# A change to a kernel

A Trainium2 kernel in Tile. Each change is traced through the code before it is run; then its result is given, and at the end why.

## The inputs

From the reference program:

~~~python
D_MODEL = 1024
BATCH = 1
SEQ = 1024
DEPTH = 1
N_META = 16
HEAD_DIM = 64
MIX_WIDTH = D_MODEL
W_A = MIX_WIDTH // 2
W_B = MIX_WIDTH - W_A
N_HEADS_A = W_A // HEAD_DIM
N_HEADS_B = W_B // HEAD_DIM
CONV_A_WIDTH = 3
CONV_B_WIDTH = 31
IN_PROJ_WIDTH = 3 * W_A + 2 * W_B
D_FF = ((8 * D_MODEL // 3 + 255) // 256) * 256
RMS_EPS = 1e-6
LN_EPS = 1e-5
kernel_name = "hybrid_shortconv_conformer_block"
_drawn_inputs = setup_inputs
def setup_inputs(seed: int = 0) -> dict:
    key = jax.random.key(seed)
    ks = jax.random.split(key, 20)
    f32 = jnp.float32
    def nrm(k, shape, scale):
        return jax.random.normal(k, shape, f32) * scale
    def gain(k, n):
        return jnp.ones((DEPTH, n), f32) + 0.05 * jax.random.normal(k, (DEPTH, n), f32)
    return {
        "x": jax.random.normal(ks[0], (BATCH, SEQ, D_MODEL), f32),
        "meta_tokens": nrm(ks[1], (N_META, D_MODEL), 1.0),
        "pre_mix_norm": gain(ks[2], D_MODEL),
        "w_in": nrm(ks[3], (DEPTH, D_MODEL, IN_PROJ_WIDTH), D_MODEL ** -0.5),
        "conv_a_w": nrm(ks[4], (DEPTH, CONV_A_WIDTH, W_A), CONV_A_WIDTH ** -0.5),
        "conv_b_w": nrm(ks[5], (DEPTH, CONV_B_WIDTH, W_B), CONV_B_WIDTH ** -0.5),
        "conv_b_bias": nrm(ks[6], (DEPTH, W_B), 0.02),
        "ln_b_gain": gain(ks[7], W_B),
        "ln_b_bias": nrm(ks[8], (DEPTH, W_B), 0.02),
        "w_out": nrm(ks[9], (DEPTH, MIX_WIDTH, D_MODEL), MIX_WIDTH ** -0.5),
        "post_mix_norm": gain(ks[10], D_MODEL),
        "pre_ffn_norm": gain(ks[11], D_MODEL),
        "w_gate": nrm(ks[12], (DEPTH, D_MODEL, D_FF), D_MODEL ** -0.5),
        "w_up": nrm(ks[13], (DEPTH, D_MODEL, D_FF), D_MODEL ** -0.5),
        "w_down": nrm(ks[14], (DEPTH, D_FF, D_MODEL), D_FF ** -0.5),
        "post_ffn_norm": gain(ks[15], D_MODEL),
    }
def setup_inputs(seed=0):
    import zlib
    import numpy as np
    out = dict(_drawn_inputs(seed))
    spreads = {}
    factors = {'conv_b_bias': 3.372, 'ln_b_bias': 6.503}
    for name, (base, spread) in spreads.items():
        noise = np.random.default_rng([zlib.crc32(name.encode()), seed]).standard_normal(out[name].shape)
        drawn = base * np.exp(spread * noise) if base else spread * noise
        out[name] = __import__('jax').numpy.asarray(drawn.astype(out[name].dtype))
    for name, factor in factors.items():
        out[name] = (out[name] * factor).astype(out[name].dtype)
    return out
~~~

## The kernel

This version passes the check below. Parts that the changes do not touch are left out, as marked.

~~~python
from contextlib import ExitStack
import concourse.bass as bass
import concourse.tile as tile
from concourse import mybir
from concourse.masks import make_identity
from concourse._compat import with_exitstack
F32 = mybir.dt.float32
F32R = mybir.dt.float32r
AF = mybir.ActivationFunctionType
ALU = mybir.AluOpType
PSUM = bass.MemoryType.PSUM
P = 128
D = 1024
SEQ = 1024
META = 16
PAD = 4
TT = PAD + META + SEQ
T3 = TT // 3
CA = 3
CB = 31
TC = SEQ + CA - 1
C3 = TC // 3
G0 = CB - 1 - META - PAD
DFF = 2816
KD = D // P
NF = DFF // P
NP = NF // 2
HALF = SEQ // 2
RMS_EPS = 1e-6
LN_EPS = 1e-5
RSCALE = -0.5
HEAD = (1, 8, 8, 8)
O_CA = 0
O_CB = O_CA + 4 * CA
O_CBB = O_CB + 4 * CB
O_LG = O_CBB + 4
O_LB = O_LG + 4
NPAR = O_LB + 4
LINE = 16
FILL = 104
NE = CB // 2 + 1
def lines(n):
    return -(-n // LINE) * LINE
@with_exitstack
def hybrid_block(ctx: ExitStack, tc: tile.TileContext, xT, x, w_first, w_in, w_out, w_gate, w_up, w_down, par, g_post, g_ffn, g_out, out):
    nc = tc.nc
    const = ctx.enter_context(tc.tile_pool(name="const", bufs=1))
    dram = ctx.enter_context(tc.tile_pool(name="dram", bufs=1, space=bass.MemoryType.DRAM))
    edge = ctx.enter_context(tc.tile_pool(name="edge", bufs=1, side="right"))
    edge.tile([P, 120], F32, name="edge")
    wp = ctx.enter_context(tc.tile_pool(name="wp", bufs=3))
    sm = ctx.enter_context(tc.tile_pool(name="sm", bufs=2))
    tp = ctx.enter_context(tc.tile_pool(name="tp", bufs=5))
    fill = ctx.enter_context(tc.tile_pool(name="fill", bufs=1))
    fill.tile([P, FILL], F32, name="fill")
    bp = ctx.enter_context(tc.tile_pool(name="bp", bufs=2))
    xs_ = ExitStack()
    xa = xs_.enter_context(tc.tile_pool(name="xa", bufs=8))
    p1 = ExitStack()
    gp = p1.enter_context(tc.tile_pool(name="gp", bufs=4))
    ct = p1.enter_context(tc.tile_pool(name="ct", bufs=2))
    fs = ExitStack()
    fp = fs.enter_context(tc.tile_pool(name="fp", bufs=1, side="right"))
    pa = ExitStack()
    aux = pa.enter_context(tc.tile_pool(name="aux", bufs=2, space=PSUM))
    px = ExitStack()
    ps1 = px.enter_context(tc.tile_pool(name="ps1", bufs=2, space=PSUM))
    order_ = ExitStack()
    order_.enter_context(tc.manual_schedule())
    ident = const.tile([P, P], F32, name="ident")
    ones = const.tile([P, P], F32R, name="ones")
    of = ones.bitcast(F32)
    nc.vector.memset(of, 1.0 / 512.0)
    pw = aux.tile([P, 512], F32, tag="a", name="warm")
    for n in (P,) * 7 + (P // 2,):
        nc.tensor.matmul(pw[:, :n], of, of[:, :n], start=True, stop=True)
    par_ = const.tile([P, lines(NPAR)], F32, name="pr")
    pr = par_[:, :NPAR]
    wsum = const.tile([P, 4, NE], F32, name="wsum")
    def big(name, dt=F32R, pool=None):
        return (pool or xg).tile([P, 4 * HALF], dt, tag="x", name=name)
    def row(pool, tag, name, n, dt=F32, **k):
        return pool.tile([P, n], dt, tag=tag, name=name, **k)
    def blocks(t):
        return t[:, : 4 * HALF].rearrange("p (a b) -> p a b", a=4)
    def mm3(o, lh, ll, rh, rl, start, stop, again=False):
        nc.tensor.matmul(o, lh, rh, start=start, stop=False, skip_group_check=again)
        nc.tensor.matmul(o, lh, rl, start=False, stop=False, skip_group_check=again)
        nc.tensor.matmul(o, ll, rh, start=False, stop=stop, skip_group_check=again)
# ... lines 90 to 92 left out
    def table(f):
        nc.scalar.activation(eps[:, 2:3], eps[:, 0:1], f)
    def rsqrt_n(ss, inv_n, e, n, name):
        v, s, t, r = (sm.tile([P, 16], F32, tag=c, name=f"{c}_{name}")[:, :n] for c in ("v", "s", "tt", "r"))
        at = eps[:, 0:1] if e == RMS_EPS else eps[:, 1:2]
        nc.scalar.activation(s, ss, AF.Abs_reciprocal_sqrt, scale=inv_n, bias=at)
        nc.vector.tensor_scalar(v, ss, inv_n, e, op0=ALU.mult, op1=ALU.add)
        nc.vector.tensor_tensor(t, s, s, op=ALU.mult)
        nc.vector.tensor_tensor(t, t, v, op=ALU.mult)
        nc.vector.scalar_tensor_tensor(r, t, 3.0, s, op0=ALU.subtract, op1=ALU.mult)
        return r
    xhb = [xa.tile([P, 2 * TT], F32R, tag="x", name=f"xh{j}").rearrange("p (a b) -> p a b", a=2) for j in range(4)]
    xlb = [xa.tile([P, 2 * TT], F32R, tag="x", name=f"xl{j}").rearrange("p (a b) -> p a b", a=2) for j in range(4)]
    xh = [xhb[k // 2][:, k % 2, :] for k in range(KD)]
    xl = [xlb[k // 2][:, k % 2, :] for k in range(KD)]
    UNITS = [(c, a) for a in range(1, 4) for c in "gv"] + [(c, a) for a in range(4) for c in "chb"]
    BASE = {"b": 0, "c": 4, "h": 8, "v": 12, "g": 16}
    raw_w, split_w = {}, {}
    def load_unit(u, cuts=(slice(0, D),)):
        ws = raw_w[u] = wp.tile([P, D], F32, tag="ws", name=f"ws_{u[0]}{u[1]}")
        for c in cuts:
            nc.sync.dma_start(ws[:, c], w_in[BASE[u[0]] + u[1]][:, c])
    def split_unit(u, eng=None):
        wh, wl = (wp.tile([P, D], F32R, tag=t, name=f"{t}_{u[0]}{u[1]}") for t in ("wh", "wl"))
        nc.scalar.copy(wh, raw_w[u])
        (eng or nc.gpsimd).tensor_tensor(wl, raw_w[u], wh.bitcast(F32), op=ALU.subtract)
        split_w[u] = [t.rearrange("p (k c) -> p k c", k=KD) for t in (wh, wl)]
    wu = {}
    def load_o(k):
        raw_w["o", k] = wp.tile([P, D], F32, tag="ws", name=f"ws_o{k}")
        nc.sync.dma_start(raw_w["o", k], w_out[k])
    def split_o(k, eng=None):
        if k in (3, 4):
            wu[k] = [held[k - 3][:, q, :] for q in range(2)]
        else:
            wu[k] = [wp.tile([P, D], F32R, tag=t, name=f"{t}_o{k}") for t in ("wh", "wl")]
        nc.scalar.copy(wu[k][0], raw_w["o", k])
        (eng or nc.vector).tensor_tensor(wu[k][1], raw_w["o", k], wu[k][0].bitcast(F32), op=ALU.subtract)
    def third(j):
        return slice(max(j * T3 - PAD, 0), (j + 1) * T3 - PAD)
    def load_x(k, cuts=(slice(None),)):
        t = row(gp, "g", f"xs{k}", G0 + TT)[:, G0 + PAD :] if k in (5, 6) else row(tp, "t", f"xs{k}", TT)[:, PAD:]
        for c in cuts:
            nc.sync.dma_start(t[:, c], xT[k][:, c])
        return t
    sa = [row(gp, "g", f"sa{j}", G0 + TT)[:, G0 + PAD :] for j in range(2)]
    def round_x(k, c=slice(None)):
        nc.scalar.activation(xh[k][:, PAD:][:, c], xs[k][:, c], AF.Copy, scale=mix[:, k : k + 1])
    def rest_x(k, c=slice(None)):
        nc.vector.scalar_tensor_tensor(xl[k][:, PAD:][:, c], xs[k][:, c], mix[:, k : k + 1], xh[k][:, PAD:][:, c].bitcast(F32), op0=ALU.mult, op1=ALU.subtract)
    def square_x(k):
        nc.scalar.activation(sa[k] if k < 2 else xs[k], xs[k], AF.Square)
    def add_x(k):
        nc.vector.tensor_tensor(sa[k % 2], sa[k % 2], xs[k], op=ALU.add)
    xs = {}
    FIRST = [("g", 0), ("v", 0), ("g", 1)]
    NU = len(FIRST) * P
    CUTS = [(0, 1), (1, 2), (2, 3), (3, 5), (5, 8)]
    raw_f = [bp.tile([P, 2 * SEQ], F32, tag="x", name=f"wf{i}") for i in range(2)]
    mix = raw_f[0][:, :KD]
    fh, fl = (fp.tile([P, KD * NU], F32R, tag=t, name=t) for t in ("fh", "fl"))
    for i, u in enumerate(FIRST):
        split_w[u] = [t.rearrange("p (k c) -> p k c", k=KD)[:, :, i * P : (i + 1) * P] for t in (fh, fl)]
    def first_raw(i):
        k0, k1 = CUTS[i]
        o = KD + k0 * NU if k0 < 5 else 0
        return raw_f[k0 // 5][:, o : o + (k1 - k0) * NU]
    def load_first(i, eng=None):
        k0, k1 = CUTS[i]
        if i:
            (eng or nc.sync).dma_start(first_raw(i), w_first[:, KD + k0 * NU : KD + k1 * NU])
        else:
            (eng or nc.sync).dma_start(raw_f[0][:, : KD + NU], w_first[:, : KD + NU])
    def split_first(i, lo=True, hi=True, eng=None):
        c = slice(CUTS[i][0] * NU, CUTS[i][1] * NU)
        if hi:
            (eng or nc.scalar.copy)(fh[:, c], first_raw(i))
        if lo:
            nc.vector.tensor_tensor(fl[:, c], first_raw(i), fh[:, c].bitcast(F32), op=ALU.subtract)
# ... lines 172 to 221 left out
    def mm_k(p, w, k, t0, n, parts):
        for j in range(parts) if isinstance(parts, int) else parts:
            ts_ = slice(t0 + j * n, t0 + (j + 1) * n)
            mm3(p[:, j, :n], w[0][:, k], w[1][:, k], xh[k][:, ts_], xl[k][:, ts_], k == 0, k == KD - 1)
    pu = {(c, 0): ps1.tile([P, 3, 512], F32, tag="p", name=f"p_{c}0") for c in "gv"}
    pg1 = aux.tile([P, 512], F32, tag="a", name="p_g1a")
    def mm_first(u, k, parts=(0, 1, 2)):
        p = pg1.rearrange("p (a b) -> p a b", a=1) if u == FIRST[2] else pu[u]
        mm_k(p, split_w[u], k, 0, T3, (0,) if u == FIRST[2] else parts)
# ... lines 231 to 243 left out
    def three(t):
        return t.rearrange("p (a b) -> p a b", a=3)
# ... lines 246 to 256 left out
    def root_x():
        ss = pu["v", 1] = ps1.tile([P, 3, 512], F32, tag="p", name="p_v1")
# ... lines 259 to 274 left out
    def gate(a):
        sg[a] = row(tp, "t", f"sg{a}", TT)
        if a == 1:
            nc.vector.tensor_tensor(sg[a][:, :T3], pg1[:, :T3], rB[:, :T3], op=ALU.mult)
        j = a == 1
        nc.vector.tensor_tensor(three(sg[a])[:, j:], pu["g", a][:, j:, :T3], rB3[:, j:], op=ALU.mult)
        nc.scalar.activation(sg[a], sg[a], AF.Sigmoid)
        nc.gpsimd.tensor_tensor(sg[a], sg[a], rB, op=ALU.mult)
    def new_g(a):
        eo = row(gp, "g", f"g{a}", G0 + TT).rearrange("p (r n) -> p r n", r=2)
        nc.gpsimd.memset(eo[:, :, : G0 // 2], 0.0)
        gpad[a] = eo[:, 0], eo[:, 1]
        return eo[:, :, G0 // 2 :]
    def value(a):
        o3 = new_g(a)
        n = T3 // 2
        for i in range(3):
            nc.vector.tensor_tensor(o3[:, :, i * n : (i + 1) * n], pu["v", a][:, i, :T3].rearrange("p (n r) -> p r n", r=2), three(sg[a])[:, i].rearrange("p (n r) -> p r n", r=2), op=ALU.mult)
    zt = [bp.tile([P, 2, SEQ], F32, tag="x", name=f"z{a}") for a in range(2)]
# ... lines 294 to 296 left out
    def halves_of(a):
        return z[a][:, :HALF], z[a][:, HALF:]
    def conv_head(a, between=None):
        if HEAD[a] > 1:
            ze, zo = halves_of(a)
            o = gpad[a][1]
            nc.scalar.activation(zo, o[:, :HALF], AF.Identity, scale=wc(a, 0), bias=pr[:, O_CBB + a : O_CBB + a + 1])
            for i in range(1, HEAD[a]):
                t = ct.tile([P, HALF], F32, tag="ct", name=f"ct{a}{i}")
                nc.scalar.activation(t, o[:, i : i + HALF], AF.Copy, scale=wc(a, i))
                nc.gpsimd.tensor_tensor(zo, zo, t, op=ALU.add)
                if between and i == 4:
                    between()
    dd = {}
    def differences(a):
        e, o = gpad[a]
        dd[a] = ct.tile([P, (G0 + TT) // 2], F32, tag="d", name=f"d{a}")
        nc.gpsimd.tensor_tensor(dd[a], e, o, op=ALU.subtract)
        nc.gpsimd.tensor_tensor(e[:, 1:], e[:, 1:], o[:, :-1], op=ALU.subtract)
    def taps(src, w, first, n, init, acc, out):
        for i in range(first, n):
            nc.vector.scalar_tensor_tensor(out if i == n - 1 else acc, src[:, i : i + HALF], w(i), init if i == first else acc, op0=ALU.mult, op1=ALU.add)
            yield
    def by_turns(*gens):
        gens = list(gens)
        while gens:
            for g in gens[:]:
                if next(g, None) is None and g.gi_frame is None:
                    gens.remove(g)
                else:
                    yield
    def conv(a):
        e, o = gpad[a]
        ze, zo = halves_of(a)
        both = aux.tile([P, 512], F32, tag="a", name=f"ac{a}")
        if HEAD[a] > 1:
            nc.scalar.copy(both, zo)
        else:
            nc.scalar.activation(both, o[:, :HALF], AF.Identity, scale=wc(a, 0), bias=pr[:, O_CBB + a : O_CBB + a + 1])
        yield from taps(o, lambda i: wc(a, i), HEAD[a], NE, both, both, both)
        ae = aux.tile([P, 512], F32, tag="a", name=f"ae{a}")
        yield from by_turns(taps(dd[a], lambda i: wb(a, 2 * i), 0, NE, both, ae, ze), taps(e[:, 1:], lambda i: wb(a, 2 * i + 1), 0, NE - 1, both, both, zo))
    def all_taps():
        for a in range(4):
            yield from conv(a)
    conv_taps = all_taps()
    def tap(n):
        for i in range(n):
            next(conv_taps, None)
    yh, yl = [None] * 8, [None] * 8
    T0 = PAD + META
    rC = r2[:, T0 - CA + 1 :]
    rS = rB[:, T0:]
    cs, cv = {}, {}
    wa = lambda a, j: pr[:, O_CA + a * CA + j : O_CA + a * CA + j + 1]
    side_of = lambda a: nc.vector if a == 3 else nc.gpsimd
    def after_c(a):
        cs[a] = row(tp, "t", f"cs{a}", TT)[:, :TC]
        nc.scalar.copy(three(cs[a]), pu["c", a][:, :, :C3])
        side_of(a).tensor_tensor(cs[a], cs[a], rC, op=ALU.mult)
    def after_h(a):
        nc.vector.tensor_tensor(three(cs[a]), pu["h", a][:, :, :C3], three(cs[a]), op=ALU.mult)
        cv[a] = row(tp, "t", f"cv{a}", TT)[:, :SEQ]
        nc.scalar.activation(cv[a], cs[a][:, 0:SEQ], AF.Copy, scale=wa(a, 0))
        for j in range(1, CA):
            u = row(tp, "t", f"u{a}{j}", TT)[:, :SEQ]
            nc.scalar.activation(u, cs[a][:, j : j + SEQ], AF.Copy, scale=wa(a, j))
            side_of(a).tensor_tensor(cv[a], cv[a], u, op=ALU.add)
        side_of(a).tensor_tensor(cv[a], cv[a], rS, op=ALU.mult)
    def after_b(a):
        yh[a], yl[a] = (yap.tile([P, SEQ], F32R, tag="y", name=f"y{c}{a}") for c in "hl")
        for q in range(2):
            s = slice(q * HALF, (q + 1) * HALF)
            nc.vector.tensor_tensor(cv[a][:, s], pu["b", a][:, q, :], cv[a][:, s], op=ALU.mult)
        nc.scalar.copy(yh[a], cv[a])
        if a < 3:
            tap(3)
            rest_y(a)
    def rest_y(a):
        nc.vector.tensor_tensor(yl[a], cv[a], yh[a].bitcast(F32), op=ALU.subtract)
    after = {"g": gate, "v": value, "c": after_c, "h": after_h, "b": after_b}
    GEO = {"g": (0, T3, 3), "v": (0, T3, 3), "c": (T0 - CA + 1, C3, 3), "h": (T0 - CA + 1, C3, 3), "b": (T0, HALF, 2)}
    LN = [(hf, a) for hf in range(2) for a in range(4)]
    hs_ = [slice(hf * HALF, (hf + 1) * HALF) for hf in range(2)]
    ln = {}
    def add_up(srcs, mids, outs):
        for q in range(3):
            for hf in range(2):
                nc.vector.tensor_tensor(outs[hf] if q == 2 else mids[hf], srcs(hf, 0) if q == 0 else mids[hf], srcs(hf, q + 1), op=ALU.add)
    def two_parts(ts, hs, ls):
        for t, h, l in zip(ts, hs, ls):
            nc.scalar.copy(h, t)
            nc.vector.tensor_tensor(l, t, h.bitcast(F32), op=ALU.subtract)
    def mean(ps, hs, ls):
        for p, h, l in zip(ps, hs, ls):
            nc.tensor.matmul(p, ones, h, start=True, stop=False)
            nc.tensor.matmul(p, ones, l, start=False, stop=True)
    def ln_sum():
        ln["zs"] = [ct.tile([P, HALF], F32, tag="ct", name=f"zs{hf}") for hf in range(2)]
        ln["sp"] = [aux.tile([P, 512], F32, tag="a", name=f"zp{hf}") for hf in range(2)]
        add_up(lambda hf, a: z[a][:, hs_[hf]], ln["sp"], ln["zs"])
        ln["zh"] = [ct.tile([P, (G0 + TT) // 2], F32R, tag="d", name=f"zh{hf}")[:, :HALF] for hf in range(2)]
        zl = row(gp, "g", "zl", G0 + TT, F32R)
        ln["zl"] = [zl[:, c] for c in hs_]
        two_parts(ln["zs"], ln["zh"], ln["zl"])
    def ln_mean():
        ln["pm"] = [aux.tile([P, 512], F32, tag="a", name=f"pm{hf}") for hf in range(2)]
# ... lines 404 to 410 left out
        ln["sp"] = [aux.tile([P, 512], F32, tag="a", name=f"qp{hf}") for hf in range(2)]
        ln["sh"], ln["sl"] = [[ct.tile([P, n], F32R, tag=t, name=f"s{c}{hf}")[:, :HALF] for hf in range(2)] for c, t, n in (("h", "d", (G0 + TT) // 2), ("l", "ct", HALF))]
        add_up(lambda hf, a: ln["sq"][hf, a], ln["sp"], [ln["sq"][hf, 0] for hf in range(2)])
        two_parts([ln["sq"][hf, 0] for hf in range(2)], ln["sh"], ln["sl"])
    def ln_var():
        ln["pv"] = [aux.tile([P, 512], F32, tag="a", name=f"pv{hf}") for hf in range(2)]
        mean(ln["pv"], ln["sh"], ln["sl"])
        for hf in range(2):
            s, s2, pv = ln["sq"][hf, 1], ln["sq"][hf, 2], ln["pv"][hf]
            nc.scalar.activation(s, pv, AF.Abs_reciprocal_sqrt, bias=eps[:, 1:2])
            nc.scalar.activation(s2, s, AF.Square)
            nc.vector.scalar_tensor_tensor(s2, pv, LN_EPS, s2, op0=ALU.add, op1=ALU.mult)
            nc.vector.scalar_tensor_tensor(pv, s2, 3.0, s, op0=ALU.subtract, op1=ALU.mult)
        table(AF.Silu)
    def ln_apply():
        for a in range(4):
            for hf in range(2):
                zz = z[a][:, hs_[hf]]
                nc.vector.scalar_tensor_tensor(zz, zz, RSCALE, ln["pv"][hf], op0=ALU.mult, op1=ALU.mult)
            nc.scalar.activation(z[a], z[a], AF.Silu, scale=pr[:, O_LG + a : O_LG + a + 1], bias=pr[:, O_LB + a : O_LB + a + 1])
    gB = {}
    def gains():
        for name, src in (("post", g_post), ("ffn", g_ffn)):
            t = row(tp, "t", f"gB_{name}", TT)[:, :D]
            nc.sync.dma_start(t, src.broadcast_to([P, D]))
            gB[name] = t
    def scale_gains():
        for t in gB.values():
            nc.scalar.mul(t, t, RSCALE)
    def start_g():
        root_x()
        nc.gpsimd.tensor_tensor(r2, rB, rB, op=ALU.mult)
        nc.vector.tensor_tensor(sg[0], sg[0], rB, op=ALU.mult)
        nc.scalar.activation(sg[0], sg[0], AF.Sigmoid)
        nc.vector.tensor_tensor(sg[0], sg[0], rB, op=ALU.mult)
        o3 = new_g(0)
        nc.vector.tensor_tensor(o3, vs.rearrange("p (n r) -> p r n", r=2), sg[0].rearrange("p (n r) -> p r n", r=2), op=ALU.mult)
        differences(0)
    def some(*fs):
        return lambda: [f() for f in fs]
    def begin(a, n, between=None):
        def f():
            differences(a)
            tap(n)
            conv_head(a, between)
        return f
    taps_ = {1: 13, 3: 14, 5: 14, 7: 16, 9: 10, 10: 16, 11: 14}
    LEAD_IN = {i: (lambda n=n: tap(n)) for i, n in taps_.items()}
    LEAD_IN.update({2: begin(1, 14), 4: begin(2, 14, lambda: split_unit(UNITS[6])), 6: some(lambda: conv_head(3), lambda: tap(14)), 8: some(lambda: differences(3), lambda: tap(14))})
    LEAD_IN.update({12: lambda: tap(40), 13: ln_sum, 16: ln_apply, 17: gains})
    AT = {(0, 2): start_g, (14, 1): ln_mean, (15, 3): ln_var}
    for i, u in enumerate(UNITS):
# ... lines 463 to 468 left out
        else:
            split_o(0, nc.gpsimd)
        if i + 2 < len(UNITS):
            load_unit(UNITS[i + 2])
        else:
            load_o(i + 2 - len(UNITS))
        if i:
            after[UNITS[i - 1][0]](UNITS[i - 1][1])
        LEAD_IN.get(i, lambda: None)()
        if u not in pu:
            pu[u] = ps1.tile([P, 3, 512], F32, tag="p", name=f"p_{u[0]}{u[1]}")
        p = pu[u]
        for k in range(KD):
            AT.get((i, k), lambda: None)()
            mm_k(p, split_w[u], k, *(GEO[u[0]] if i else (0, T3, (1, 2))))
        if i == 0:
            fs.close()
            ya = ExitStack()
            yap = ya.enter_context(tc.tile_pool(name="yap", bufs=8, side="right"))
    assert next(conv_taps, 0) == 0
    split_o(1, nc.gpsimd)
    load_o(2)
    after_b(3)
# ... lines 492 to 496 left out
    xg = ctx.enter_context(tc.tile_pool(name="xg", bufs=8, reuse_waits="tile"))
    se = ctx.enter_context(tc.tile_pool(name="se", bufs=2))
    p2 = ExitStack()
    hp = p2.enter_context(tc.tile_pool(name="hp", bufs=3))
    jp = ya.enter_context(tc.tile_pool(name="jp", bufs=2))
    banks = [ctx.enter_context(tc.tile_pool(name=f"b{i}", bufs=1, space=PSUM, reuse_waits="tile")) for i in range(8)]
    def bank(i, name):
        return banks[i].tile([P, 512], F32, tag="p", name=name)
    OUT_BANKS = [(2, 3), (7, 4), (5, 6)]
    held = [xg.tile([P, 2, D], F32R, tag="x", name=f"w_o{k}") for k in (3, 4)]
    for a in range(4):
        if a % 2 == 0:
            yb = [big(f"yb{c}{a}").rearrange("p (a b) -> p a b", a=2) for c in "hl"]
        yh[4 + a], yl[4 + a] = (t[:, a % 2, :] for t in yb)
        oh, ol = (t[4 + a].rearrange("p (n r) -> p r n", r=2) for t in (yh, yl))
        z2 = z[a].rearrange("p (r n) -> p r n", r=2)
        nc.scalar.copy(oh, z2)
# ... lines 514 to 517 left out
    hd = [dram.tile([P, D], F32, tag=f"hd{i}", name=f"hd{i}") for i in range(KD)]
    def leave_psum(i, p, s1, col):
        jk = jp.tile([P, D], F32, tag="jk", name=f"jk{i}", bufs=3)
        for q in range(2):
            d = slice(q * 512, (q + 1) * 512)
            sq = jp.tile([P, 512], F32, tag="sq", name=f"sq{i}{q}")
            nc.scalar.activation(sq, p[q], AF.Square, accum_out=s1[:, 4 * q + col : 4 * q + col + 1])
            nc.vector.tensor_tensor(jk[:, d], p[q], gB["post"][:, d], op=ALU.mult)
        return jk
    raw = {}
    def residual_x(i):
        h = hp.tile([P, D], F32, tag="h", name=f"h{i}")
        nc.sync.dma_start(h, x[i * P : (i + 1) * P, :])
        return h
    def norms(grp, left, s1, hs, between=None, first=None):
        n_ = len(grp)
        v = sm.tile([P, 16], F32, tag="s2", name=f"pm{grp[0]}")
        nc.vector.tensor_tensor(v[:, :n_], s1[:, 0:n_], s1[:, 4 : 4 + n_], op=ALU.add)
        r = rsqrt_n(v[:, :n_], 1.0 / D, RMS_EPS, n_, f"pm{grp[0]}")
        if first:
            first()
        v2 = sm.tile([P, 16], F32, tag="s2", name=f"pf{grp[0]}")
        n = {}
        for q, i in enumerate(grp):
            nc.vector.scalar_tensor_tensor(hs[i], left[i], r[:, q : q + 1], hs[i], op0=ALU.mult, op1=ALU.add)
            n[i] = row(tp, "t", f"hn{i}", TT)[:, :D]
            nc.scalar.activation(n[i], hs[i], AF.Square, accum_out=v2[:, q : q + 1])
            nc.sync.dma_start(hd[i], hs[i])
        if between:
            between()
        r = rsqrt_n(v2[:, :n_], 1.0 / D, RMS_EPS, n_, f"pf{grp[0]}")
        for q, i in enumerate(grp):
            nc.vector.scalar_tensor_tensor(n[i], hs[i], r[:, q : q + 1], gB["ffn"], op0=ALU.mult, op1=ALU.mult)
        return n
    def turn(i, n, at=(0, 1)):
        c = slice((i % 4) * P, (i % 4 + 1) * P)
        for q in range(2):
            pt = bank(at[q], f"pt{i}_{q}")
            for k in range(4):
                nc.tensor.transpose(pt[:, k * P : (k + 1) * P], n[:, (4 * q + k) * P : (4 * q + k + 1) * P], ident)
            p4 = pt.rearrange("p (a b) -> p a b", a=4)
            nc.scalar.copy(raw[q, i // 4][:, :, c], p4)
            if (q, i // 4) == (0, 0):
                nc.scalar.copy(B11[0][:, :, c], p4)
                nc.vector.tensor_tensor(B11[1][:, :, c], p4, B11[0][:, :, c].bitcast(F32), op=ALU.subtract)
    xd = {i: dram.tile([P, D], F32, tag=f"xd{i}", name=f"xd{i}") for i in range(3)}
    def send(i, n, t):
        nc.vector.transpose(t.rearrange("p (j k q) -> p j k q", j=4, k=8), n.rearrange("p (k j q) -> p j k q", k=8, j=4))
        nc.sync.dma_start(xd[i], t)
    def fetch(i, n):
        for j in range(4):
            src = xd[i].rearrange("(i r) (j x) -> j r i x", i=4, j=4)[j]
            nc.sync.dma_start(n[32 * j : 32 * j + 32].rearrange("r (i x) -> r i x", i=4), src)
    def receive(i, n):
        c = slice(i * P, (i + 1) * P)
        split4 = lambda t: t[:, :, c].rearrange("p k (i q) -> p k i q", i=4)
        for q in range(2):
            n4 = n.rearrange("p (i k q) -> p k i q", i=4, k=8)[:, 4 * q : 4 * q + 4]
            if q == 0:
                nc.scalar.copy(split4(B11[0]), n4)
                nc.vector.tensor_tensor(split4(B11[1]), n4, split4(B11[0]).bitcast(F32), op=ALU.subtract)
            nc.scalar.copy(split4(raw[q, 0]), n4)
    st = None
    free = [5, 6, 7, 4, 0, 1, 2, 3]
    def piece(name):
        return st.tile([P, 512], F32, tag="s", name=name)
    def add(o, a, b, eng=None):
        (eng or nc.vector).tensor_tensor(o, a, b, op=ALU.add)
    def sub(o, a, b, eng=None):
        (eng or nc.vector).tensor_tensor(o, a, b, op=ALU.subtract)
    def mul(o, a, b, eng=None):
        (eng or nc.vector).tensor_tensor(o, a, b, op=ALU.mult)
    n_ops = [0]
    def operand_hi(src, name, place=None):
        pool, tag = place or (wp, ("wh", "wl")[n_ops[0] % 2])
        t = pool.tile([P, 2, 512], F32R, tag=tag, name=f"op_{name}", bufs=3)
        if not place:
            n_ops[0] += 1
        nc.scalar.copy(t[:, 0, :], src)
        return t
    def halves(f, o, a, b):
        for h in range(2):
            s = slice(2 * h, 2 * h + 2)
            f(o[:, s, :], a[:, s, :], b[:, s, :])
    names = ("A11", "A12", "A22", "S1", "S2", "S3", "S4")
    gd = {n: [dram.tile([P, 2, 512], F32R, tag=f"gd{n}_{j}", name=f"gd{n}_{j}") for j in range(NP)] for n in names}
    class Pair:
        def __init__(self, j):
            self.j, self.u, self.pb, self.at, self.v = j, {}, {}, {}, {}
            if j > 2:
                for i in range(2):
                    self.load(i)
        def load(self, i, ms=(0, 1)):
            j = self.j
            for m, src in [(m, (w_gate, w_up)[m]) for m in ms]:
                if i == 1 or ((m, j % 2) == (0, 0) if j > 1 else (m, j) == (1, 1)):
                    t = row(tp, "t", f"u{j}{m}{i}", TT)[:, :D]
                else:
                    t = wp.tile([P, D], F32, tag="ws", name=f"u{j}{m}{i}")
                nc.sync.dma_start(t, src[i * NP + j])
                self.u[m, i] = t
        def a_side(self, n, m):
            a11, a12 = self.u[m, 0][:, :512], self.u[m, 0][:, 512:]
            if n not in (1, 2):
                a21, a22 = self.u[m, 1][:, :512], self.u[m, 1][:, 512:]
            if n == 1:
                s = a11
            elif n == 6:
                add(a21, a21, a22)
                sub(a11, a21, a11)
                s = a11
            elif n == 2:
                s = a12
            elif n == 5:
                s = a21
            elif n == 7:
                sub(a21, a22, a11)
                s = a21
            elif n == 3:
                sub(a12, a12, a11)
                s = a12
            else:
                s = a22
            return s
        def product(self, n, ops):
            where = {1: "x1", 2: "x1", 6: "y1", 5: "y2", 7: "x2", 4: "x2", 3: "y3"}[n]
            for m in range(2):
                if n not in (2, 4):
                    self.at[where, m] = free.pop(0)
                    self.pb[where, m] = bank(self.at[where, m], f"{where}{self.j}{m}")
                p = self.pb[where, m]
                ks = [slice(k * P, (k + 1) * P) for k in range(4)]
                if n == 6 and self.j == 0:
                    for q, (l, r) in enumerate(((0, 0), (1, 0), (0, 1))):
                        for k in range(4):
                            nc.tensor.matmul(p, ops[m][:, l, ks[k]], X[n][r][:, k, :], start=q == 0 and k == 0, stop=q == 2 and k == 3)
                    continue
                for k in range(4):
                    mm3(p, ops[m][:, 0, ks[k]], ops[m][:, 1, ks[k]], X[n][0][:, k, :], X[n][1][:, k, :], n not in (2, 4) and k == 0, k == 3, n in (2, 4))
            def left():
                for m in range(2):
                    self.leave(n, m, self.pb[where, m])
                    if n not in (1, 7):
                        free.append(self.at[where, m])
            return left
        def leave(self, n, m, p):
            v, j = self.v, self.j
            if n == 1:
                v["U2", m] = piece(f"U2{j}{m}") if j % 2 else se.tile([P, 512], F32, tag="s", name=f"U2{j}{m}")
# ... lines 667 to 675 left out
            elif n == 5:
                v["U4", m] = piece(f"U4{j}{m}")
                add(v["U4", m], p, v["U2", m])
            elif n == 7:
                v["C22", m] = piece(f"C22{j}{m}")
# ... lines 681 to 685 left out
            else:
                add(v["U2", m], p, v["U2", m])
                self.glu("U2", m)
                if m == 1 and 1 < j < NP - 1:
                    self.sums(nc.gpsimd)
        def glu(self, c, m):
            v = self.v
            if m == 0:
                nc.scalar.activation(v[c, 0], v[c, 0], AF.Silu)
            else:
                mul(v[c, 0], v[c, 0], v[c, 1], None if (self.j, c) == (NP - 1, "U2") else nc.gpsimd)
        def split(self, *names):
            for name in names:
                t, o = self.v.pop(name), gd[name][self.j]
                hi = HI[0][:, n_hi[0] % 4, :]
                n_hi[0] += 1
                nc.scalar.copy(hi, t)
                sub(t.bitcast(F32R), t, hi.bitcast(F32))
                nc.sync.dma_start(o[:, 0, :].bitcast(F32), hi.bitcast(F32))
                nc.sync.dma_start(o[:, 1, :].bitcast(F32), t)
        def sums(self, eng=None):
            v = self.v
            v["A11"], v["A12"], v["S3"], v["A22"] = v["G11"], v["U2", 0], v["U4", 0], v["C22", 0]
            v["S1"] = piece(f"GS1{self.j}")
            add(v["S1"], v["S3"], v["A22"], eng)
            sub(v["S3"], v["A11"], v["S3"], eng)
            v["S2"] = piece(f"GS2{self.j}")
            sub(v["S2"], v["S1"], v["A11"], eng)
            v["S4"] = piece(f"GS4{self.j}")
            sub(v["S4"], v["A12"], v["S2"], eng)
            for k in [k for k in v if k not in names]:
                del v[k]
    def group(grp, ks, at):
        pm = {i: [bank(b, f"po{i}{q}") for q, b in enumerate(OUT_BANKS[j])] for j, i in enumerate(grp)}
        def mm(i, k):
            c = slice(i * P, (i + 1) * P)
            for q in range(2):
                d = slice(q * 512, (q + 1) * 512)
                mm3(pm[i][q], yh[k][:, c], yl[k][:, c], wu[k][0][:, d], wu[k][1][:, d], k == ks[0], k == ks[-1])
        for s, k in enumerate(ks[:-2]):
            at.get(s, lambda: None)()
            for i in grp:
                mm(i, k)
        at.get(6, lambda: None)()
        for i in grp:
            for k in ks[-2:]:
                mm(i, k)
        s1 = sm.tile([P, 16], F32, tag="s1", name=f"s1_{grp[0]}")
        return s1, {i: leave_psum(i, pm[i], s1, q) for q, i in enumerate(grp)}
    def ahead(k=None, n=None):
        def f():
            if k is not None:
                split_o(k)
            if n is not None:
                load_o(n)
        return f
    up, middle = list(range(KD)), [5, 6, 7, 3, 4, 0, 1, 2]
    load_o(4)
    hs = {i: residual_x(i) for i in (0, 1, 2)}
    pairs = {j: Pair(j) for j in range(3)}
    s1, left = group((0, 1, 2), up, {0: ahead(3, 5), 1: ahead(4, 6), 2: lambda: [ahead(5, 7)(), scale_gains(), table(AF.Abs_reciprocal_sqrt)], 3: ahead(6, 0), 4: ahead(7, 1), 6: ahead(None, 2)})
    B11 = [blocks(big(f"B11{j}", pool=bp)) for j in "hl"]
    for q in range(2):
        raw[q, 0] = blocks(big(f"raw{q}0", F32))
    hn = norms((0, 1, 2), left, s1, hs)
    for i in range(3):
        send(i, hn[i], left[i])
    for i in range(3):
        fetch(i, hn[i])
    def turns(*grp, at=(0, 1)):
        return lambda: [turn(i, hn.pop(i), at if q else (0, 1)) for q, i in enumerate(grp)]
    def back(i):
        return lambda: receive(i, hn.pop(i))
    hs = {i: residual_x(i) for i in (3, 4, 5)}
    s1, left = group((3, 4, 5), middle, {1: ahead(0, 5), 2: ahead(1, 6), 3: lambda: [ahead(2, 7)(), back(0)()], 4: back(1), 5: back(2)})
    hn = norms((3, 4, 5), left, s1, hs)
    n_hi = [0]
    X = {1: B11}
    def t1_sum(i):
        c = slice(i * P, (i + 1) * P)
        r11, r12 = raw[0, 0], raw[0, 1]
        sub(r11[:, :, c], r12[:, :, c], r11[:, :, c])
    def t2_sum(i):
        c = slice(i * P, (i + 1) * P)
        sub(T2r[:, :, c], r22[:, :, c], r11[:, :, c])
    def t2_hi(i):
        c = slice(i * P, (i + 1) * P)
        nc.scalar.copy(X[6][0][:, :, c], T2r[:, :, c])
    def t2_lo(i):
        c = slice(i * P, (i + 1) * P)
        sub(X[6][1][:, :, c], T2r[:, :, c], X[6][0][:, :, c].bitcast(F32))
    def split_lo(o, src):
        for h in range(2):
            s = slice(2 * h, 2 * h + 2)
            sub(o[1][:, s, :], src[:, s, :], o[0][:, s, :].bitcast(F32))
    def pair(name, pools):
        return [blocks(big(f"{name}{j}", pool=p)) for j, p in zip("hl", pools)]
    def copy_hi(o, src):
        for h in range(2):
            s = slice(2 * h, 2 * h + 2)
            nc.scalar.copy(o[0][:, s, :], src[:, s, :])
    order = [(j, n) for n in (1, 2, 6, 5, 7, 3, 4) for j in range(2)]
    order += [(j, n) for j in range(2, NP) for n in (1, 6, 2, 5, 7, 3, 4)]
    made, sums = {}, {}
    LEAD = 2
    def a_side(s, *places):
        if s >= len(order) or s in made:
            return
        j, n = order[s]
        if j > 1 and n == 1 and j + 1 < NP:
            pairs[j + 1] = Pair(j + 1)
        src = sums.pop(s, None) or [pairs[j].a_side(n, m) for m in range(2)]
        t = [operand_hi(src[m], f"{n}_{j}{m}", places[m] if places else None) for m in range(2)]
        for m in range(2):
            sub(t[m][:, 1, :], src[m], t[m][:, 0, :].bitcast(F32))
        made[s] = t
    def pairs_load():
        split_o(7)
        pairs[1].load(0, (0,))
    def early():
        for q in range(2):
            raw[q, 1] = blocks(big(f"raw{q}1", F32))
        turns(4, 5, at=(5, 6))()
        pairs[1].load(0, (1,))
        for i in range(2):
            t1_sum(i)
        a_side(0)
        a_side(1, (hp, "h"), (jp, "jk"))
    hs = {i: residual_x(i) for i in (6, 7)}
    s1, left = group((6, 7), up, {1: ahead(5), 2: lambda: [split_o(6), pairs[0].load(0)], 3: pairs_load, 5: turns(3), 6: early})
    r11, r21, r12, r22 = raw[0, 0], raw[1, 0], raw[0, 1], raw[1, 1]
    X[2] = pair("B21", (None, None))
    T2r = blocks(big("T2r", F32))
    results = {s: pairs[order[s][0]].product(order[s][1], made.pop(s)) for s in range(2)}
    def between():
        pairs[0].load(1)
        results[0]()
        split_lo(X[2], r21)
        a_side(2)
    hn = norms((6, 7), left, s1, hs, between, lambda: copy_hi(X[2], r21))
    del left, hs
    table(AF.Silu)
    ya.close()
    p2.close()
    rp = ctx.enter_context(tc.tile_pool(name="rp", bufs=5, side="right", reuse_waits="tile"))
    st = ctx.enter_context(tc.tile_pool(name="st", bufs=11, reuse_waits="tile"))
    X[6] = pair("T2", (rp, rp))
    a_side(3)
    for f in (t2_sum, t2_hi, t2_lo):
        for i in range(2):
            f(i)
    def t1():
        X[5] = pair("T1", (None, rp))
        copy_hi(X[5], r11)
        split_lo(X[5], r11)
    def t3():
        halves(sub, r12, r22, r12)
        X[7] = pair("T3", (rp, None))
        T4.append(blocks(big("T4l")))
        copy_hi(X[7], r12)
        split_lo(X[7], r12)
    def b22():
        T4.append(blocks(big("T4h")))
        X[3] = pair("B22", (rp, None))
        copy_hi(X[3], r22)
        split_lo(X[3], r22)
    def t4():
        l, h = T4
        X[4] = h, l
        halves(sub, r21, r21, T2r)
        copy_hi(X[4], r21)
        split_lo(X[4], r21)
        HI.append(blocks(big("HI")))
    HI, T4 = [], []
    WB = {}
    last_gain = []
    def load_b(b, g):
        n_ = min(4, NP - 4 * g)
        pool = {(0, 0): bp, (0, 1): bp, (0, 2): rp, (1, 0): rp, (2, 1): rp, (2, 2): rp, (3, 1): rp}.get((b, g))
        t = WB[b, g] = blocks(big(f"wb{b}{g}", F32, pool))
        src = w_down[4 * g : 4 * g + n_, :, b // 2, b % 2 * 512 : (b % 2 + 1) * 512]
        for k in range(n_) if b == 0 else (slice(0, n_),):
            nc.sync.dma_start(t[:, k, :], src[k]) if b == 0 else nc.scalar.dma_start(t[:, k, :], src.rearrange("j p c -> p j c"))
    def load_pair(j, i):
        return lambda: pairs[j].load(i)
# ... lines 871 to 875 left out
    def load(n, an, j, tag):
        if (n, j) not in loads:
            if n == 4 and j >= NP - 2:
                if not late_a:
                    late_a.append(blocks(big("a4")))
                k = 2 * (j - NP + 2)
                loads[n, j] = late_a[0][:, k : k + 2, :]
            else:
                loads[n, j] = wp.tile([P, 2, 512], F32R, tag=tag, name=f"a{n}_{j}")
            nc.gpsimd.dma_start(loads[n, j], gd[an][j])
    for s, (j, n) in enumerate(order):
        if s < 2:
            continue
        done = pairs[j].product(n, made.pop(s))
        if s == 2:
            results.pop(1)()
            turns(6, 7, at=(2, 3))()
            sums[4] = [pairs[0].a_side(6, m) for m in range(2)]
        if s == len(order) - 1:
            load(1, "A11", 2, "ws")
            load(1, "A11", 3, "wh")
        results.pop(s - 1, lambda: None)()
        if s == 2:
            for f in (t1_sum, t2_sum):
                for i in range(2, 4):
                    f(i)
            a_side(4)
            for f in (t2_hi, t2_lo):
                for i in range(2, 4):
                    f(i)
        if s == len(order) - 3:
            for q in range(2):
                load(1, "A11", q, "ws")
        for f in extra.get(s, ()):
            f()
        a_side(s + LEAD)
        if s in (13, 16):
            pairs[s == 16].sums()
        if s in first_splits:
            pairs[first_splits[s][0]].split(*first_splits[s][1:])
        elif j > 2:
            pairs[j - 1].split(*later_splits.get(n, ()))
        if (j, n) == (NP - 1, 2):
            last_gain.append(row(tp, "t", "gB_out", TT)[:, :D])
            nc.scalar.dma_start(last_gain[0], g_out.broadcast_to([P, D]))
        if j == NP - 1:
            for b, g in {6: ((0, 0), (0, 1)), 2: ((0, 2),), 5: ((1, 0),), 7: ((1, 1),)}.get(n, ()):
                load_b(b, g)
        results[s] = last = done
# ... lines 925 to 927 left out
    hold = {}
    def keep(n, pool):
        if n not in hold:
            hold[n] = blocks(big(n, F32, pool))
        return hold[n]
    free += [i for i in range(8) if i not in free]
    QX = [bank(free[i], f"qx{i}") for i in range(4)]
    QY = [bank(free[4 + i], f"qy{i}") for i in range(4)]
    ssq = [[sm.tile([P, 16], F32, tag="sp", name=f"sp{t}{dh}", bufs=4) for dh in range(2)] for t in range(2)]
    def squares(i, dh, src):
        jk = piece(f"jo{i}{dh}")
        nc.scalar.activation(jk, src, AF.Square, accum_out=ssq[i // 4][dh][:, i % 4 : i % 4 + 1])
    hr = {}
    def residual(ti):
        hr[ti] = row(tp, "t", f"hr{ti}", TT)[:, :D]
        (nc.scalar if ti < 4 else nc.sync).dma_start(hr[ti], hd[ti])
    def scale(ti, r, y, q):
        dq = slice(q * 512, (q + 1) * 512)
        nc.vector.scalar_tensor_tensor(y, y, r, hr[ti][:, dq], op0=ALU.mult, op1=ALU.add)
        nc.sync.dma_start(out[ti * P : (ti + 1) * P, dq], y)
    def use_b(b, g):
        for j in range(4 * g, min(4 * g + 4, NP)):
            wd[j][b] = WB[b, g][:, j % 4, :]
    work, made = [], {}
    later_b = {3: (1, 2), 12: (2, 0), 14: (2, 1), 16: (2, 2), 19: (3, 0), 21: (3, 1), 23: (3, 2)}
    def down(n, an, bside, banks, begin, leave, held=2):
        for j in range(NP - held):
            work.append([n, j, an, bside, [(banks[i], i, j, begin and j == 0, False, not begin, None) for i in range(4)]])
        for j in range(NP - held, NP - 1):
            work.append([n, j, an, bside, []])
        work.append([n, NP - 1, an, bside, [(banks[i], i, j, False, j == NP - 1, not begin, leave) for i in range(4) for j in range(NP - held, NP)]])
    AHEAD = 4
    def load_step(s):
        if s < len(work):
            n, j, an = work[s][:3]
            load(n, an, j, ("ws", "wh")[s // 3 % 2])
    ready = {}
    def bsum(s):
        if s < len(work):
            ready[s] = work[s][3](work[s][1])
    def sides(s):
        bsum(s + 1)
        if s < len(work):
            n, j = work[s][:2]
            b = ready.pop(s)
            if (n, j) not in made:
                side(n, j, b)
    def side(n, j, b):
        if n == 4 and j >= NP - 6:
            k = j - NP + 6
            if k % 2 == 0:
                late_b.append(blocks(big(f"db{n}_{j}", pool=(bp, bp, rp)[k // 2])))
            t = late_b[-1][:, k % 2 * 2 : k % 2 * 2 + 2, :]
        else:
            t = wp.tile([P, 2, 512], F32R, tag="wl", name=f"db{n}_{j}")
        nc.scalar.copy(t[:, 0, :], b)
        sub(t[:, 1, :], b, t[:, 0, :].bitcast(F32))
        made[n, j] = t
    late_b = []
    def run():
        bsum(0)
        for s in range(LEAD):
            sides(s)
        todo = []
        for s, (n, j_, _, _, mms) in enumerate(work):
            for bank_, i, j, b, e, again, leave in mms:
                c = slice(i * P, (i + 1) * P)
                oa, ob = loads[n, j], made[n, j]
                mm3(bank_, oa[:, 0, c], oa[:, 1, c], ob[:, 0, :], ob[:, 1, :], b, e, again)
                if e and leave:
                    todo.append(lambda f=leave, i=i, b=bank_: f(i, b))
            load_step(s + AHEAD)
            if s in later_b:
# ... lines 1001 to 1033 left out
    after = []
    def in_place(f, o, a, b):
        def made(j):
            f(wd[j][o], wd[j][a], wd[j][b])
            return wd[j][o]
        return made
    def leave5(i, p):
        nc.scalar.copy(keep("E5", None)[:, i, :], p)
    def leave1(i, p):
        nc.scalar.copy(keep("E1", None)[:, i, :], p)
    def leave2(i, p):
        squares(i, 0, p)
        mul(keep("D11", None)[:, i, :], p, g0)
    def leave6(i, p):
        E1, E5 = hold["E1"], hold["E5"]
        add(E1[:, i, :], p, E1[:, i, :])
        sub(E5[:, i, :], E1[:, i, :], E5[:, i, :])
    def leave7(i, p):
        t = keep("D22", None)[:, i, :]
        add(t, p, hold["E1"][:, i, :])
        add(p, p, hold["E5"][:, i, :])
        squares(4 + i, 1, t)
        return lambda: mul(t, t, g1)
    def finish3():
        tot = sm.tile([P, 16], F32, tag="tot", name="tot0")
        add(tot[:, :4], ssq[0][0][:, :4], ssq[0][1][:, :4])
        r = rsqrt_n(tot[:, :4], 1.0 / D, RMS_EPS, 4, "out0")
        def one(ti):
            for q, t in enumerate(("D11", "E1")):
                scale(ti, r[:, ti : ti + 1], hold[t][:, ti, :], q)
            residual(4 + ti)
        after.extend([lambda ti=ti: one(ti) for ti in range(4)])
    def leave3(i, p):
        t = hold["E1"][:, i, :]
        add(t, p, t)
        squares(i, 1, t)
        if i == 3:
            after.append(finish3)
        return lambda: mul(t, t, g1)
    def finish4(rest):
        for f in rest:
            f()
        known = sm.tile([P, 16], F32, tag="tot", name="known")
        nc.vector.tensor_scalar(known[:, :4], ssq[1][1][:, :4], 1.0 / D, RMS_EPS, op0=ALU.mult, op1=ALU.add)
        for i in range(4):
            p, y, c = QX[i], hold["E5"][:, i, :], slice(i, i + 1)
            squares(4 + i, 0, p)
            v, s, t, r = (sm.tile([P, 16], F32, tag=n, name=f"{n}_out{4 + i}")[:, :1] for n in ("v", "s", "tt", "r"))
# ... lines 1082 to 1101 left out
_OUT = (1, SEQ, D)
def kernel(**inputs):
# ... lines 1104 to 1107 left out
    def cols(v, n):
        v = v.reshape(-1, n, P)
        return np.transpose(v, (2, 1, 0)).reshape(P, -1)
# ... lines 1111 to 1122 left out
    def units(w, n):
        return w.reshape(KD, P, n, P).transpose(2, 1, 0, 3).reshape(n, P, D)
    w_in_u = units(a["w_in"][0], 20)
    first = np.stack([w_in_u[u].reshape(P, KD, P) for u in (16, 12, 17)], axis=2).reshape(P, -1)
# ... lines 1127 to 1142 left out
    args = [nc.dram_tensor(k, v.shape, mybir.dt.from_np(v.dtype), kind="ExternalInput").ap() for k, v in arrays.items()]
    args.append(nc.dram_tensor("out", (SEQ, D), F32, kind="ExternalOutput").ap())
# ... lines 1145 to 1149 left out
~~~

## The check

Each version is built for the chip and then run in the instruction-level simulator with its race detector on. The run must end, and the outputs must be finite and agree with the reference within bounds. A version can fail by a data race, a semaphore race, a deadlock, NaN or inf, wrong values, a read of memory that it has not written, or a refusal by the build. The simulator fills memory that was never written with NaN and refuses most reads of bytes that still belong to an earlier tile. Tile gives a tile its slot at its first write; tiles of one tag take their slots in the order in which the code first writes them, while other ready work may be reordered; a deadlock over slots is found when the kernel is built.

## Change 1, to the kernel above

~~~diff
--- before.py
+++ after.py
@@ -364,7 +364,8 @@
             side_of(a).tensor_tensor(cv[a], cv[a], u, op=ALU.add)
         side_of(a).tensor_tensor(cv[a], cv[a], rS, op=ALU.mult)
     def after_b(a):
-        yh[a], yl[a] = (yap.tile([P, SEQ], F32R, tag="y", name=f"y{c}{a}") for c in "hl")
+        y = big(f"y{a}", pool=rp)
+        yh[a], yl[a] = y[:, :SEQ], y[:, SEQ:]
         for q in range(2):
             s = slice(q * HALF, (q + 1) * HALF)
             nc.vector.tensor_tensor(cv[a][:, s], pu["b", a][:, q, :], cv[a][:, s], op=ALU.mult)
@@ -484,7 +485,7 @@
         if i == 0:
             fs.close()
             ya = ExitStack()
-            yap = ya.enter_context(tc.tile_pool(name="yap", bufs=8, side="right"))
+            rp = ctx.enter_context(tc.tile_pool(name="rp", bufs=4, side="right", reuse_waits="tile"))
     assert next(conv_taps, 0) == 0
     split_o(1, nc.gpsimd)
     load_o(2)
@@ -529,13 +530,11 @@
         h = hp.tile([P, D], F32, tag="h", name=f"h{i}")
         nc.sync.dma_start(h, x[i * P : (i + 1) * P, :])
         return h
-    def norms(grp, left, s1, hs, between=None, first=None):
+    def norms(grp, left, s1, hs, between=None):
         n_ = len(grp)
         v = sm.tile([P, 16], F32, tag="s2", name=f"pm{grp[0]}")
         nc.vector.tensor_tensor(v[:, :n_], s1[:, 0:n_], s1[:, 4 : 4 + n_], op=ALU.add)
         r = rsqrt_n(v[:, :n_], 1.0 / D, RMS_EPS, n_, f"pm{grp[0]}")
-        if first:
-            first()
         v2 = sm.tile([P, 16], F32, tag="s2", name=f"pf{grp[0]}")
         n = {}
         for q, i in enumerate(grp):
@@ -693,7 +692,7 @@
             if m == 0:
                 nc.scalar.activation(v[c, 0], v[c, 0], AF.Silu)
             else:
-                mul(v[c, 0], v[c, 0], v[c, 1], None if (self.j, c) == (NP - 1, "U2") else nc.gpsimd)
+                mul(v[c, 0], v[c, 0], v[c, 1], None if self.j < 2 or (self.j, c) == (NP - 1, "U2") else nc.gpsimd)
         def split(self, *names):
             for name in names:
                 t, o = self.v.pop(name), gd[name][self.j]
@@ -786,19 +785,23 @@
             nc.scalar.copy(o[0][:, s, :], src[:, s, :])
     order = [(j, n) for n in (1, 2, 6, 5, 7, 3, 4) for j in range(2)]
     order += [(j, n) for j in range(2, NP) for n in (1, 6, 2, 5, 7, 3, 4)]
-    made, sums = {}, {}
+    made, high, sums = {}, {}, {}
     LEAD = 2
-    def a_side(s, *places):
+    def a_high(s, *places):
         if s >= len(order) or s in made:
             return
         j, n = order[s]
         if j > 1 and n == 1 and j + 1 < NP:
             pairs[j + 1] = Pair(j + 1)
         src = sums.pop(s, None) or [pairs[j].a_side(n, m) for m in range(2)]
-        t = [operand_hi(src[m], f"{n}_{j}{m}", places[m] if places else None) for m in range(2)]
-        for m in range(2):
-            sub(t[m][:, 1, :], src[m], t[m][:, 0, :].bitcast(F32))
-        made[s] = t
+        made[s] = [operand_hi(src[m], f"{n}_{j}{m}", places[m] if places else None) for m in range(2)]
+        high[s] = src
+    def a_low(s):
+        for m, src in enumerate(high.pop(s, ())):
+            sub(made[s][m][:, 1, :], src, made[s][m][:, 0, :].bitcast(F32))
+    def a_side(s, *places):
+        a_high(s, *places)
+        a_low(s)
     def pairs_load():
         split_o(7)
         pairs[1].load(0, (0,))
@@ -807,27 +810,28 @@
             raw[q, 1] = blocks(big(f"raw{q}1", F32))
         turns(4, 5, at=(5, 6))()
         pairs[1].load(0, (1,))
+        a_side(0)
+        a_side(1, (hp, "h"), (jp, "jk"))
+        X[2] = pair("B21", (rp, rp))
+        copy_hi(X[2], raw[1, 0])
+        split_lo(X[2], raw[1, 0])
         for i in range(2):
             t1_sum(i)
-        a_side(0)
-        a_side(1, (hp, "h"), (jp, "jk"))
     hs = {i: residual_x(i) for i in (6, 7)}
     s1, left = group((6, 7), up, {1: ahead(5), 2: lambda: [split_o(6), pairs[0].load(0)], 3: pairs_load, 5: turns(3), 6: early})
     r11, r21, r12, r22 = raw[0, 0], raw[1, 0], raw[0, 1], raw[1, 1]
-    X[2] = pair("B21", (None, None))
     T2r = blocks(big("T2r", F32))
     results = {s: pairs[order[s][0]].product(order[s][1], made.pop(s)) for s in range(2)}
     def between():
         pairs[0].load(1)
         results[0]()
-        split_lo(X[2], r21)
         a_side(2)
-    hn = norms((6, 7), left, s1, hs, between, lambda: copy_hi(X[2], r21))
+    hn = norms((6, 7), left, s1, hs, between)
     del left, hs
     table(AF.Silu)
     ya.close()
     p2.close()
-    rp = ctx.enter_context(tc.tile_pool(name="rp", bufs=5, side="right", reuse_waits="tile"))
+    rq = ctx.enter_context(tc.tile_pool(name="rq", bufs=1, side="right", reuse_waits="tile"))
     st = ctx.enter_context(tc.tile_pool(name="st", bufs=11, reuse_waits="tile"))
     X[6] = pair("T2", (rp, rp))
     a_side(3)
@@ -840,28 +844,25 @@
         split_lo(X[5], r11)
     def t3():
         halves(sub, r12, r22, r12)
-        X[7] = pair("T3", (rp, None))
-        T4.append(blocks(big("T4l")))
+        X[7] = [blocks(big("T3h", pool=rp)), X[6][0]]
         copy_hi(X[7], r12)
         split_lo(X[7], r12)
     def b22():
-        T4.append(blocks(big("T4h")))
-        X[3] = pair("B22", (rp, None))
+        X[3] = [blocks(big("B22h", pool=rp)), X[5][0]]
         copy_hi(X[3], r22)
         split_lo(X[3], r22)
     def t4():
-        l, h = T4
-        X[4] = h, l
+        X[4] = X[6]
         halves(sub, r21, r21, T2r)
         copy_hi(X[4], r21)
         split_lo(X[4], r21)
         HI.append(blocks(big("HI")))
-    HI, T4 = [], []
+    HI = []
     WB = {}
     last_gain = []
     def load_b(b, g):
         n_ = min(4, NP - 4 * g)
-        pool = {(0, 0): bp, (0, 1): bp, (0, 2): rp, (1, 0): rp, (2, 1): rp, (2, 2): rp, (3, 1): rp}.get((b, g))
+        pool = {(0, 0): bp, (0, 1): bp, (0, 2): rp, (1, 0): rq, (2, 1): rp, (2, 2): rp, (3, 1): rp}.get((b, g))
         t = WB[b, g] = blocks(big(f"wb{b}{g}", F32, pool))
         src = w_down[4 * g : 4 * g + n_, :, b // 2, b % 2 * 512 : (b % 2 + 1) * 512]
         for k in range(n_) if b == 0 else (slice(0, n_),):
@@ -894,6 +895,8 @@
         if s == len(order) - 1:
             load(1, "A11", 2, "ws")
             load(1, "A11", 3, "wh")
+        if s > 2:
+            a_high(s + LEAD)
         results.pop(s - 1, lambda: None)()
         if s == 2:
             for f in (t1_sum, t2_sum):
@@ -908,7 +911,7 @@
                 load(1, "A11", q, "ws")
         for f in extra.get(s, ()):
             f()
-        a_side(s + LEAD)
+        a_low(s + LEAD)
         if s in (13, 16):
             pairs[s == 16].sums()
         if s in first_splits:
@@ -976,7 +979,7 @@
         if n == 4 and j >= NP - 6:
             k = j - NP + 6
             if k % 2 == 0:
-                late_b.append(blocks(big(f"db{n}_{j}", pool=(bp, bp, rp)[k // 2])))
+                late_b.append(blocks(big(f"db{n}_{j}", pool=(bp, bp, rq)[k // 2])))
             t = late_b[-1][:, k % 2 * 2 : k % 2 * 2 + 2, :]
         else:
             t = wp.tile([P, 2, 512], F32R, tag="wl", name=f"db{n}_{j}")
~~~

### Trace

1. Hunks, in order.
   - `after_b`: each a takes one `rp` tile `[P, 2048]`, tag "x", with yh/yl as its two 1024-column halves.
   - `yap` (8 bufs of 4 KiB) becomes `rp` (4 bufs, right side, in `ctx`), opened at i = 0.
   - `norms` loses `first`.
   - `glu`: the multiply goes to VectorE for j < 2.
   - `a_side` is split into `a_high` and `a_low` with a dict `high`.
   - `early`: B21 is built here, in `(rp, rp)`, before `t1_sum`; the later `X[2]` creation and split go.
   - The old five-buffer `rp` goes; `rq` has one buffer.
   - `t3`, `b22`, `t4`: T3h and B22h in `rp`; T3's low part is `X[6][0]`, B22's low part is `X[5][0]`, and `X[4] = X[6]`. The T4 list goes.
   - `load_b` (1,0) and the last `late_b` tile move to `rq`.
   - The main loop calls `a_high` before the results and `a_low` after `extra`.

2. Space. `yap` held 8 x 4096 = 32768 bytes per partition; the new `rp` holds 4 x 8192 = 32768. Later the old `rp` was 5 x 8192 = 40960, and `rp` plus `rq` is 32768 + 8192 = 40960. `ya` now holds only `jp`, opened after `hp`, so `ya.close()` then `p2.close()` is still last-in-first-out. Space is unchanged at both points.

3. Is `rp` defined before `after_b` first runs? It is bound at the end of trip i = 0. `after_b(0)` runs one trip after unit b0, whose index is 8, so at i = 9. `big` receives `pool=rp`, so the not yet bound `xg` is never evaluated. The halves `y[:, :SEQ]` and `y[:, SEQ:]` are 1024 columns each of 2048. `nc.scalar.copy(yh[a], cv[a])` and `rest_y` write them all before any matmul reads them. Nothing wrong here.

4. B21 in `early`: can it get `rp` slots, and is its source complete? The four slots hold y0 to y3. `early` is `at[6]`, called after the loop over `ks[:-2]`. For `up` that means k = 0 to 5 have been issued, and k = 0 to 3 in group (6,7) are the last reads of y0 to y3. B21h and B21l can therefore take the first two freed slots, waiting only on TensorE work issued earlier. Source `raw[1, 0]`: columns of tiles 0, 1, 2 come from `back(0)`, `back(1)`, `back(2)`, and tile 3 from `turns(3)` at step 5. Complete.

5. Moving `t1_sum` behind `a_side(0)` and `a_side(1)`: `sub(r11[:, :, c], r12[:, :, c], r11[:, :, c])` touches `raw[0, 0]` and `raw[0, 1]` only, while B21 reads `raw[1, 0]`. The columns i = 0, 1 of `raw[0, 1]` were written by `turns(4, 5)`. The order is harmless.

6. The split helper: at s = 2 `a_high` is skipped, but `a_side(4)` is called explicitly and pops `high[4]`; `a_low(4)` then finds an empty tuple. At s = 3, `a_high(5)` writes the high half and `a_low(5)` the low half, both before `product` at s = 5. At s = 76, the last of 77 entries, `a_high(78)` returns at once. Every low half has a writer before its read.

7. The `glu` change runs a two-input multiply on VectorE with SBUF pieces, all starting at partition 0. That is legal.

8. How long does each X[n] live? `product` reads `X[n][0]` and `X[n][1]` for whatever j it is given, and `order` is:
   - s = 0 to 13: n in (1, 2, 6, 5, 7, 3, 4), each for j = 0, 1;
   - s = 14 to 76: for j = 2 to 10, n in (1, 6, 2, 5, 7, 3, 4).
   So X[2] is read at s = 2, 3, 16, ..., 72 and X[6] at s = 4, 5, 15, ..., 71. No printed line rebuilds X[2] or X[6] per j.

9. Slots of `rp`, by hand. Four slots, one tag "x". y0 to y3 go first and are dead after group (6,7). Then B21h and B21l take two (step 4). `X[6] = pair("T2", (rp, rp))` takes the other two, written in `t2_hi` and `t2_lo` before the main loop. All four slots are now full, with readers as late as s = 72 for B21 and s = 71 for T2; through `X[4] = X[6]` T2's tiles are read even at s = 76.

10. Next `rp` request: `X[5] = pair("T1", (None, rp))` in `t1`. T1h comes from `xg`, T1l from `rp`. Its first write is `split_lo(X[5], r11)`. Is a slot free? None: the four holders of step 9 all have reads still to come. The exact place of the `t1` call in `extra` is in the lines left out, but `product(0, 5)` at s = 6 indexes X[5], so `t1` must run before that in code order. The first B21 read for j = 2 is at s = 16.

11. Does anything break the wait? T1l's write needs the release of B21h, B21l, T2h or T2l, the earliest of which follows matmuls of s = 72. Those are behind `product(0, 5)` on TensorE, whose `mm3` takes `X[n][1]`, T1l, as moving operand. The Trainium skill's TensorE page says matmuls keep program order, with only weight loads pulled ahead. Reordering before emission does not help either: the kernel is written inside `tc.manual_schedule()`, where every engine issues its instructions in the order written. Thus T1l waits for s = 72 or later, which waits for s = 6, which waits for T1l.

12. Could the new `rq` or `xg` lend a slot? `rq` is a separate pool, first written by `load_b(1, 0)` at (10, 5). `xg` is named by `None`, not used for T1l. The old arrangement put B21 in `xg` and gave `rp` five slots for T2h, T2l, T1l, T3h and B22h, exactly five. The new one puts B21h, B21l, T2h, T2l, T1l, T3h, B22h, seven long-lived tiles, into four slots. The count cannot be met.

13. A second fault, in the aliasing. `X[7]`'s low part is `X[6][0]`, so `split_lo(X[7], r12)` overwrites T2h before s = 8, yet `product(2, 6)` at s = 15 still reads T2h as T2. Likewise `split_lo(X[3], r22)` overwrites T1h, needed by `product(2, 5)` at s = 17, and `t4` overwrites both T2 tiles, T3's low part among them. Tile orders these accesses, so they do not race; the products for j = 2 to 10 would use wrong operands, and values would be wrong.

14. The late loads: `rq`'s single slot serves `wb10` and later the last `late_b` tile. When `wb10` is last read depends partly on lines of `run` left out, so this is not judged.

15. Ranking. The slot cycle of steps 9 to 12 is certain on every schedule and is met while the kernel is built, before any value exists. The aliasing of step 13 would give wrong numbers only in a kernel that got past it. The forecast is a deadlock over the slots of `rp`, first at T1l.

Verdict before the run: it deadlocks (chance of passing: 3 in 100).

### Result

The version deadlocked.

~~~text
DeadlockException: Deadlock detected!
Tile u200_3520 (needed by I-3521, InstDMACopy from kernel.py::616) is waiting for a slot of tag 't' of pool 'tp' (bufs=5); all of that tag's slots are held by u001_3124, u011_3126, u101_3242, u110_2990, u111_3244.
Tile T1l_3317 (needed by I-3320, InstTensorTensor from kernel.py::586) is waiting for a slot of tag 'x' of pool 'rp' (bufs=4); all of that tag's slots are held by B21h_3004, B21l_3005, T2h_3158, T2l_3159.
If the tiles on a line above must be live at the same time, raise bufs= for their tag or give some of them another tag.
  line 1148, in kernel: with tile.TileContext(nc, schedule_with_timeline_sim=True) as tc:
~~~

## Trying a fix

Steps 9 to 12 found it: T1l_3317 lacks a slot in `rp` (bufs=4), held by B21h_3004, B21l_3005, T2h_3158 and T2l_3159. The `tp` wait of u200_3520 likely follows from that stall. Step 13's aliases need mending too: all operands need separate live tiles.

~~~diff
--- before.py
+++ after.py
@@ -813,5 +813,5 @@
         a_side(0)
         a_side(1, (hp, "h"), (jp, "jk"))
-        X[2] = pair("B21", (rp, rp))
+        X[2] = pair("B21", (None, None))
         copy_hi(X[2], raw[1, 0])
         split_lo(X[2], raw[1, 0])
@@ -834,5 +834,5 @@
     rq = ctx.enter_context(tc.tile_pool(name="rq", bufs=1, side="right", reuse_waits="tile"))
     st = ctx.enter_context(tc.tile_pool(name="st", bufs=11, reuse_waits="tile"))
-    X[6] = pair("T2", (rp, rp))
+    X[6] = pair("T2", (rp, rq))
     a_side(3)
     for f in (t2_sum, t2_hi, t2_lo):
@@ -845,13 +845,13 @@
     def t3():
         halves(sub, r12, r22, r12)
-        X[7] = [blocks(big("T3h", pool=rp)), X[6][0]]
+        X[7] = pair("T3", (rp, None))
         copy_hi(X[7], r12)
         split_lo(X[7], r12)
     def b22():
-        X[3] = [blocks(big("B22h", pool=rp)), X[5][0]]
+        X[3] = pair("B22", (rp, None))
         copy_hi(X[3], r22)
         split_lo(X[3], r22)
     def t4():
-        X[4] = X[6]
+        X[4] = pair("T4", (None, None))
         halves(sub, r21, r21, T2r)
         copy_hi(X[4], r21)
~~~

`rp` then holds T2h, T1l, T3h and B22h, and `rq` T2l, free after s = 71 for `wb10` at s = 73. `xg` ends with B21 and T4 pairs, T1h, T3l, B22l and HI: eight. In `early` the tiles of k = 3 to 5 free four slots for two raw tiles and B21. Pool sizes stay. The remaining risk is the changed operand order against left-out `extra` calls and late loads; a pass is likely. Chance of passing: 82 in 100.

The patched version passed the check.

The patched version passed, so the cure holds for the check; it was not run on a chip. It enlarges no pool and moves tiles instead: `rp` and `rq` keep five buffers in all. It gives up B21 in `rp` and the reuse of T2's and T1's tiles for T3, B22 and T4; building B21 in `early` stays. No run tested the alias lines apart from the pools.

## Why change 1 failed

The rule comes from the message: a tile waits until one of its tag's `bufs` holders is released. A request deadlocks when every holder's release comes after work that needs the request itself. Before the change B21 sat in `xg`, and `rp` had five slots for its five long-lived tiles, so each kept its slot until its last product. T3, B22 and T4 also had tiles of their own.

On a chip. The build stops while the instructions are being ordered, so no program exists and nothing reaches a chip.

The trace in hindsight. Steps 9 to 12 decided it, naming the waiting tile, its writer and all four holders. Step 13's aliasing fault was not run, because the build stopped first; by code order it stands, and the patched version lacks it, since T3, B22 and T4 get tiles of their own. Step 10 left the place of `t1` in `extra` to unprinted lines but bounded it by s = 6; step 14 left `run` unjudged. The trace did not foresee the `tp` wait, which was gone once the `rp` slots and the aliases were mended.

To carry over. When a change gives a tag more long-lived tiles or fewer buffers, list the tag's tiles with their last readers, and check that each new request can get a slot whose release does not wait, directly or through other work, on that request itself.
